# A change to a kernel

A Trainium2 kernel in raw Bass. Each change is traced through the code before it is run; then its result is given, and at the end why.

## The inputs

From the reference program:

~~~python
D_MODEL = 1024
BATCH = 1
SEQ = 256
DEPTH = 2
EPS = 1e-6
HG_HEADS = 4
HG_HEAD_DIM = 128
HG_DIM = HG_HEADS * HG_HEAD_DIM
GLA_HEADS = 4
GLA_DK = 64
GLA_DV = 128
GLA_KDIM = GLA_HEADS * GLA_DK
GLA_VDIM = GLA_HEADS * GLA_DV
GLA_RANK = 16
GLA_TAU = 16.0
LA_CHUNK = 64
NSA_HEADS = 8
NSA_KV_GROUPS = 2
NSA_REP = NSA_HEADS // NSA_KV_GROUPS
NSA_DH = 64
NSA_DIM = NSA_HEADS * NSA_DH
NSA_KV_DIM = NSA_KV_GROUPS * NSA_DH
CMP_STRIDE = 16
CMP_BLK = 2 * CMP_STRIDE
CMP_HID = 128
SLC_BLK = 64
N_SEL = 16
WIN = 512
Q_BLOCK = 128
ROPE_THETA = 500000.0
ROT_DIM = NSA_DH // 4
N_BRANCH = 3
FF_DIM = ((8 * D_MODEL // 3 + 255) // 256) * 256
IN_SPLITS = (HG_DIM, HG_DIM, HG_DIM, HG_DIM,
             GLA_KDIM, GLA_KDIM, GLA_VDIM, GLA_RANK, GLA_VDIM,
             NSA_DIM, NSA_KV_DIM, NSA_KV_DIM, NSA_KV_DIM, NSA_KV_DIM, NSA_KV_DIM, NSA_KV_DIM,
             3 * NSA_HEADS,
             N_BRANCH * D_MODEL)
IN_COLS = sum(IN_SPLITS)
CHUNK = 64
N_ODD = DEPTH // 2
def setup_inputs(seed=0):
    out = dict(first_inputs(seed))
    for name, value in second_inputs(seed + 1).items():
        if name != "x":
            out[name + "_2"] = value
    return out
def setup_inputs(seed=0):
    import zlib
    import numpy as np
    out = dict(_drawn_inputs(seed))
    spreads = {}
    factors = {'hg_lb': 2.908,
     'hg_norm_g': 4.204,
     'gla_norm_g': 3.474,
     'cmp_pos_k': 22.271,
     'pool_scale_2': 3.583,
     'rel_bias_2': 4.864,
     'ssm_conv_b_2': 5.849,
     'ssm_D_2': 3.702,
     'ssm_norm_w_2': 3.419,
     'moe_b_group_2': 17.644,
     'moe_b_expert_2': 22.626,
     'cmp_pos_v': 2.886,
     'norm2_g': 3.132}
    for name, (base, spread) in spreads.items():
        noise = np.random.default_rng([zlib.crc32(name.encode()), seed]).standard_normal(out[name].shape)
        drawn = base * np.exp(spread * noise) if base else spread * noise
        out[name] = __import__('jax').numpy.asarray(drawn.astype(out[name].dtype))
    for name, factor in factors.items():
        out[name] = (out[name] * factor).astype(out[name].dtype)
    return out
~~~

## The kernel

This version passes the check below. Parts that the changes do not touch are left out, as marked.

~~~python
import math
from contextlib import ExitStack
import numpy as np
import concourse.bass as bass
from concourse import mybir
ALU = mybir.AluOpType
ACT = mybir.ActivationFunctionType
F32 = mybir.dt.float32
U32 = mybir.dt.uint32
AX_X = mybir.AxisListType.X
P = 128
T = 256
TT = T // P
D = 1024
KD = D // P
DEPTH = 2
EPS = 1e-6
# ... lines 18 to 21 left out
RING = 4
# ... lines 23 to 28 left out
NSA_H, NSA_G, NSA_DH = 8, 2, 64
# ... lines 30 to 41 left out
SSM_IN = 2048
KS = SSM_IN // P
SSM_H, SSM_P, SSM_G, SSM_N, SSM_CONV = 32, 64, 8, 128, 4
KX = (SSM_IN + 2 * SSM_G * SSM_N) // P
E_G, E_PER = 4, 8
E_N = E_G * E_PER
# ... lines 48 to 84 left out
LAG = 5
# ... lines 86 to 158 left out
def constants():
# ... lines 160 to 163 left out
    ones = np.ones((P, P), np.float32)
# ... lines 165 to 167 left out
    for base in (0, NSA_DH):
# ... lines 169 to 176 left out
    for base in (0, NSA_DH):
# ... lines 178 to 200 left out
        self.sem, self.n, self.base = sem, 0, 0
# ... lines 202 to 204 left out
class InOrder:
    def __init__(self, eng, count):
        self.eng, self.count = eng, count
    def __call__(self, ins):
        ins.then_inc(self.count.sem, self.count.one())
        self.eng.wait_ge(self.count.sem, self.count.n)
# ... lines 211 to 213 left out
        self.unit_done, self.high_done, self.split = unit_done, high_done, split
# ... lines 215 to 224 left out
class Units:
    def __init__(self, ring, n):
        self.ring, self.first, self.n = ring, ring.place, n
        self.done0, self.split0, self.high0 = ring.unit_done.n, ring.split.n, ring.high_done.n
        self.turn = []
# ... lines 230 to 239 left out
    def done(self, i):
        return self.ring.unit_done.sem, self.done0 + i + 1
    def arrived(self, pe, i):
        pe.wait_ge(self.ring.split.sem, self.split0 - RING + i + 1)
        return self.halves(i)
    def halves(self, i):
        s = (self.first + i) % RING
        return self.ring.high[:, s, :], self.ring.low[:, s, :]
    def scalar(self, act, i):
        if self.more[i]:
            s = (self.first + i) % RING
            act.wait_ge(*self.done(i))
            act.wait_ge(self.ring.raw_full[s], 16 * self.turn[i])
            self.ring.round_high(act, s).then_inc(self.ring.high_done.sem, 1)
    def vector(self, dve, i):
        if self.more[i]:
            dve.wait_ge(self.ring.high_done.sem, self.high0 + i + 1)
            self.ring.take_low(dve, (self.first + i) % RING).then_inc(self.ring.split.sem, 1)
    def sync(self, sp, which=None):
        for i in range(self.n) if which is None else which:
            if self.load_more[i]:
                sp.wait_ge(self.ring.split.sem, self.split0 + i + 1)
                self.ring.load(sp, self.first + i + 2 * RING, (self.first + i) % RING)
def three_products(pe, out, stationary, moving, start, stop, **more):
    (sh, sl), (mh, ml) = stationary, moving
    pe.matmul(out, sh, mh, start=start, stop=False, **more)
    pe.matmul(out, sl, mh, start=False, stop=False, **more)
    return pe.matmul(out, sh, ml, start=False, stop=stop, **more)
class Product:
    def __init__(self, units, block0, tiles, kt, banks, token_major=False):
        self.units, self.block0, self.kt, self.banks, self.token_major = units, block0, kt, banks, token_major
        self.pairs = []
        for j in range((tiles + 1) // 2):
            last = block0 + min(2 * (j + 1), tiles) * kt - 1
# ... lines 274 to 286 left out
    def wait(self, eng, j):
        eng.wait_ge(*self.pairs[j][2])
# ... lines 289 to 291 left out
    def after_read(self, eng, j):
        eng.wait_ge(self.read(j), self.pairs[j][1] + 1)
    def tensor(self, pe, x, j, only=None, ready=None):
        b, before, done, tiles = self.pairs[j]
# ... lines 296 to 299 left out
        for m in range(tiles):
# ... lines 301 to 303 left out
            if self.token_major:
                for k in range(self.kt):
# ... lines 306 to 312 left out
                    if m == 1 and k % 4 == 3:
                        ins.then_inc(self.units.ring.unit_done.sem, 1)
                continue
            for k in range(self.kt):
# ... lines 317 to 323 left out
                if blk % BLOCKS == BLOCKS - 1:
                    ins.then_inc(self.units.ring.unit_done.sem, 1)
# ... lines 326 to 330 left out
        self.ps, self.read, self.done, self.first, self.n = ps, read, done, first, n
        self.reads, self.turn = [0] * n, 0
    def take(self):
        b = self.turn
        self.turn = (b + 1) % self.n
        self.reads[b] += 1
        return b
def hybrid_and_moe(nc, stream, const_in, par1_in, lb_in, par2_in, par3_in, ada_in, c_in, bias_in, x_in, out):
    with ExitStack() as everywhere:
# ... lines 340 to 342 left out
        def signal(name):
            counts.append(Count(sem(name)))
            return counts[-1]
# ... lines 346 to 355 left out
        ps = everywhere.enter_context(nc.psum_tensor("ps", [P, 8, BANK], F32))
# ... lines 357 to 361 left out
        xT = sb("xT", [P, KD, T])
# ... lines 363 to 366 left out
        mgain = sb("mgain", [P, 5, KD])
        sq = sb("sq", [P, KD, T])
        stat = sb("stat", [P, 4, T])
# ... lines 370 to 382 left out
        def P2(name):
            at, w = PAR2[name]
            return par2[:, at:at + w]
# ... lines 386 to 393 left out
        ident, ones = C("ident"), C("ones")
        ring = Ring(stream, raw, high, low, [sem(f"raw_full{i}") for i in range(RING)], signal("unit_done"),
                    signal("high_done"), signal("unit_split"))
        banks = Banks(ps, [sem(f"bank_read{i}") for i in range(4)], signal("bank_done"), 0, 4)
# ... lines 398 to 401 left out
        stored = sem("output_stored")
        dve_step, act_step, pool_step = signal("dve_step"), signal("act_step"), signal("pool_step")
        squares, summed, variance, deviation = (signal(n) for n in ("squares", "summed", "variance", "deviation"))
# ... lines 405 to 409 left out
        def new_block():
            for c in counts:
                c.base = c.n
            return nc.Block()
        def tell(ins, count):
            return ins.then_inc(count.sem, count.one())
        def first_loads(sp):
            for c in range(KD // 2):
                sp.dma_start(xT[:, 2 * c:2 * c + 2, :], x_in[:, 2 * c:2 * c + 2, :]).then_inc(x_loaded[c], 16)
# ... lines 419 to 439 left out
            act.dma_start(par3[:, :], par3_in).then_inc(late_loaded, 16)
        ring.loads = [1] * RING
# ... lines 442 to 451 stand in the diff
        def square_gained(act, c):
            for k in (2 * c, 2 * c + 1):
                ins = act.activation(gained(k), xT[:, k, :], ACT.Square, scale=P3("final_1")[:, k:k + 1])
            tell(ins, gained_squares)
        def add_gained(pe, c):
# ... lines 457 to 477 stand in the diff
                self.gain, self.shift, self.out = gain, shift, out
            def ready(self, pe, c):
                pe.wait_ge(norm_split.sem, norm_split.base + c + 1)
            def scalar(self, act):
                act.wait_ge(variance.sem, variance.base + 1)
                tell(act.activation(stat[:, 1, :], stat[:, 0, :], ACT.Sqrt), deviation)
                self.scalar_tiles(act)
            def scalar_tiles(self, act):
                done = InOrder(act, act_step)
                out = self.out
                for c in range(KD // 2):
                    act.wait_ge(norm_scaled.sem, norm_scaled.base + c + 1)
                    for m in (2 * c, 2 * c + 1):
                        ins = act.activation(out[:, m, :], out[:, m, :], ACT.Identity, bias=self.shift[:, m:m + 1])
# ... lines 492 to 496 left out
            def vector_tiles(self, dve):
# ... lines 498 to 508 left out
                dve.wait_ge(deviation.sem, deviation.base + 1)
# ... lines 510 to 515 left out
        class FirstNorm(Norm):
            def scalar(self, act):
                act.wait_ge(variance.sem, variance.base + 1)
                tell(act.activation(stat[:, 1, :], stat[:, 2, :], ACT.Sqrt), deviation)
                tell(act.activation(stat[:, 3, :], stat[:, 0, :], ACT.Sqrt), deviation)
                self.scalar_tiles(act)
# ... lines 522 to 527 left out
            def normed_x(self, dve, i):
                if i == 0:
                    dve.wait_ge(deviation.sem, deviation.base + 2)
# ... lines 531 to 544 left out
            def sync(self, sp):
                for i in range(self.n):
                    self.w.sync(sp, [i])
            def tensor(self, pe, j):
                self.prod.tensor(pe, self.x, j, None, self.ready if j == 0 else None)
            def unit(self, dve, i):
                self.w.vector(dve, i)
            def scalar(self, act, j):
                for i in self.prod.units_of(j):
                    self.w.scalar(act, i)
                self.prod.after_read(act, j)
# ... lines 556 to 568 left out
                def _(sp):
                    res.sync(sp)
                @block.tensor
                def _(pe):
                    for j in range(KD // 2):
                        res.prod.tensor(pe, res.x, j)
                        if j:
                            add_squares(pe, j - 1)
                    add_squares(pe, KD // 2 - 1)
                @block.scalar
                def _(act):
                    for j in range(KD // 2):
                        res.scalar(act, j)
                        square_tiles(act, j)
                @block.vector
                def _(dve):
                    for j in range(KD // 2):
                        units = list(res.prod.units_of(j))
                        for i in units[:-1]:
                            res.unit(dve, i)
                        res.add(dve, j)
                        res.unit(dve, units[-1])
# ... lines 591 to 593 left out
        class Entry:
# ... lines 595 to 598 left out
            def at(self, count, of, n):
                return count.sem, count.base + self.turn * of + n
            def halves(self, n):
# ... lines 602 to 641 left out
            def deviation(self, act):
                act.wait_ge(*self.at(variance, 1, 1))
                tell(act.activation(first_halves[:, 1, :], first_halves[:, 0, :], ACT.Sqrt), deviation)
            def column(self, dve):
                dve.wait_ge(*self.at(summed, 1, 1))
                tell(dve.tensor_scalar(first_halves[:, 0, :].unsqueeze(2), ps[:, 4:4 + TT, 0:1], 1.0 / D, EPS, ALU.mult, ALU.add), variance)
                dve.wait_ge(*self.at(deviation, 1, 1))
# ... lines 649 to 798 left out
            def sync(self, sp):
                for p in self.mine:
                    self.w.sync(sp, self.units(p))
            def tensor(self, pe, p, only=None):
                _, prod, j = self.pairs[p]
                prod.tensor(pe, h, j, only=only)
# ... lines 805 to 807 left out
            def scalar(self, act, p):
                name, prod, j = self.pairs[p]
                units = self.units(p)
                for i in units[:-1]:
                    self.w.scalar(act, i)
                if name in ("hq", "hog", "gog"):
                    dst = {"hq": hq, "hog": hog, "gog": gog}[name]
                    acc = prod.wait(act, j)
                    act.activation(dst[:, 2 * j:2 * j + 2, :], acc.rearrange("p (m t) -> p m t", m=2), ACT.Silu) \
                        .then_inc(prod.read(j), 1)
                self.w.scalar(act, units[-1])
# ... lines 819 to 864 left out
                def _(sp):
                    first_loads(sp)
                    proj.sync(sp)
                @block.tensor
                def _(pe):
                    entry.tensor(pe, None, lambda pe, j, x, only, ready: proj.early_tensor(pe, mine[j], x, only, ready))
                @block.scalar
                def _(act):
                    entry.scalar(act, None, lambda act, j: proj.early_scalar(act, mine[j]))
                @block.vector
                def _(dve):
                    entry.vector(dve, None, lambda dve, j: proj.early_vector(dve, mine[j], entry.row_twice()))
# ... lines 877 to 889 left out
                def _(sp):
                    proj.sync(sp)
                    sp.wait_ge(late_loaded, 16 * 4)
                @block.tensor
                def _(pe):
                    for p in mine:
                        proj.tensor(pe, p)
# ... lines 897 to 919 left out
                def _(act):
                    log_sigmoid_tail(act, dist, (to_act.sem, to_act.base + 1), to_dve)
                    proj.scalar(act, mine[0])
                    act.wait_ge(to_act.sem, to_act.base + 2)
                    act.activation(flat(hk[:, :, :]), flat(hk[:, :, :]), ACT.Exp)
                    log_sigmoid_tail(act, dist, (to_act.sem, to_act.base + 3), to_dve)
                    for p in mine[1:]:
                        proj.scalar(act, p)
# ... lines 928 to 931 left out
                def _(sp):
                    proj.sync(sp)
                @block.tensor
                def _(pe):
                    for t in range(TT):
                        ins = pe.transpose(ps[:, 4, t * 32:t * 32 + 24], glr[32:32 + 24, t * P:(t + 1) * P],
                                           ident[32:32 + 24, 32:32 + 24])
                    tell(ins, to_dve)
                    for p in mine:
                        proj.tensor(pe, p)
                    for m in range(2):
                        ins = pe.matmul(ps[:, 5, m * T:(m + 1) * T], P1("gla_w2", layer)[0:GLA_RANK, m * P:(m + 1) * P],
                                        glr[0:GLA_RANK, :], start=True, stop=True)
                    tell(ins, to_dve)
# ... lines 946 to 963 left out
                def _(act):
                    for p in mine:
                        proj.scalar(act, p)
                    log_sigmoid_tail(act, W[:, 2, 0:2 * T], (to_act.sem, to_act.base + 1), to_dve2)
        rstd_ready, rstd_spread, blocks_laid = signal("head_rstd_ready"), signal("head_rstd_spread"), signal("blocks_laid")
        def linear_attention(q, k, v, g, tiles, dk, gate, gain, branch, proj, plan, n_tail):
# ... lines 970 to 996 left out
            with new_block() as block:
                @block.sync
                def _(sp):
                    proj.sync(sp)
                @block.vector
                def _(dve):
# ... lines 1003 to 1008 left out
                    def halves(a, lv):
# ... lines 1010 to 1078 left out
                    dve.wait_ge(deviation.sem, deviation.base + 1)
# ... lines 1080 to 1094 left out
                def _(act):
# ... lines 1096 to 1117 left out
                    act.wait_ge(variance.sem, variance.base + 1)
# ... lines 1119 to 1182 left out
        def attention(block, items, q_of, k_of, add_of, weight_of, small, prob, turned, values, act_after,
# ... lines 1184 to 1186 left out
            def _(pe):
# ... lines 1188 to 1193 left out
                def turn(i):
# ... lines 1195 to 1278 left out
            def sync(self, sp, items=None):
                for p in self.mine if items is None else items:
                    w, i = self.units[p]
                    w.sync(sp, [i])
# ... lines 1283 to 1286 left out
            def tensor(self, pe, p):
                n, c = divmod(MIX_ORDER[p], 3)
                if c < 2:
                    self.gate[n].tensor(pe, h, 0, only=c)
                else:
                    b = n // (KD // 2)
                    self.branch[n].tensor(pe, (yh[:, b, :, :], yl[:, b, :, :]), 0)
            def scalar(self, act, p):
                n, c = divmod(MIX_ORDER[p], 3)
                w, i = self.units[p]
                if c == 1:
                    acc = self.gate[n].wait(act, 0)
                    if 2 <= n < AHEAD:
                        self.branch[n - 2].after_read(act, 0)
                    act.activation(self.sig(n), acc, ACT.Tanh, scale=0.5).then_inc(self.gate[n].read(0), 1)
                w.scalar(act, i)
# ... lines 1303 to 1332 left out
                def _(sp):
                    mix.sync(sp)
                @block.scalar
                def _(act):
                    for p in mine:
                        mix.scalar(act, p)
                @block.tensor
                def _(pe):
                    for j in range(4):
                        tell(pe.matmul(ps[:, 4 + j % 4, :], C("rot"), flat(qk[:, 2 * j:2 * j + 2, :]), start=True,
                                       stop=True), to_dve)
                    for p in mine:
                        mix.tensor(pe, p)
                @block.vector
                def _(dve):
                    done = InOrder(dve, dve_step)
                    cos, sin = (C(n).unsqueeze(1).broadcast_to([P, 2, T]) for n in ("cos", "sin"))
                    for j in range(4):
                        x = qk[:, 2 * j:2 * j + 2, :]
                        turned = W[:, j % 2, 0:BANK].rearrange("p (m t) -> p m t", m=2)
                        dve.wait_ge(to_dve.sem, to_dve.base + j + 1)
                        dve.tensor_tensor(turned, ps[:, 4 + j % 4, :].rearrange("p (m t) -> p m t", m=2), sin, ALU.mult)
                        done(dve.tensor_tensor(x, x, cos, ALU.mult))
                        done(dve.tensor_tensor(x, x, turned, ALU.add))
                    for p in mine:
                        mix.vector(dve, p)
        def compress(w, mix, turns):
# ... lines 1360 to 1363 left out
            mine, last = taken[:6], taken[6:]
            with new_block() as block:
                @block.sync
                def _(sp):
                    mix.sync(sp, mine)
                    w.sync(sp)
                    mix.sync(sp, last)
# ... lines 1371 to 1407 left out
                def _(pe):
                    for p in mine:
                        mix.tensor(pe, p)
                    for i in range(2):
                        pe.wait_ge(to_pe.sem, to_pe.base + i + 1)
                        halves = [w.arrived(pe, 2 * i + u) for u in range(2)]
                        for j in range(2 * BLOCKS):
# ... lines 1415 to 1418 left out
                            if j % BLOCKS == BLOCKS - 1:
                                ins.then_inc(ring.unit_done.sem, 1)
# ... lines 1421 to 1456 left out
        def compressed_probabilities(mix, turns):
# ... lines 1458 to 1463 left out
            with new_block() as block:
                @block.sync
                def _(sp):
                    mix.sync(sp)
# ... lines 1468 to 1483 left out
                def _(dve):
# ... lines 1485 to 1487 left out
                    pairs = pc.rearrange("p t (g h) n -> p t g h n", g=NSA_G)
# ... lines 1489 to 1511 left out
                def _(act):
                    act.wait_ge(to_act.sem, to_act.base + 1)
                    tell(act.activation(W[:, 1, 0:BANK], W[:, 1, 0:BANK], ACT.Exp, scale=NSA_DH ** -0.5), to_dve)
                    for p in mine:
                        mix.scalar(act, p)
# ... lines 1517 to 1553 left out
                def _(sp):
                    mix.sync(sp)
# ... lines 1556 to 1562 left out
        class Modulation:
# ... lines 1564 to 1568 left out
            def sync(self, sp, upto):
                if self.loads == 0:
                    sp.dma_start(self.c[:, :], c_in).then_inc(c_loaded, 16)
                for i in range(self.loads, min(upto + 2, self.n)):
                    self.loads = i + 1
                    if i >= 2:
                        sp.wait_ge(ada_used.sem, self.lo + i - 1)
                    sp.dma_start(self.rows[:, i % 2, :], ada_in[self.lo + i, :, :]).then_inc(ada_full[i % 2], 16)
            def scalar(self, act):
                act.wait_ge(c_loaded, 16 * (self.turn + 1))
                tell(act.activation(self.c[:, :], self.c[:, :], ACT.Silu), c_ready)
# ... lines 1580 to 1618 left out
                def _(sp):
                    mix.sync(sp)
                    out.sync(sp)
                    for i in range(w.n):
                        w.sync(sp, [i])
                        mods.sync(sp, rows(i // 4, i % 4))
                    down.sync(sp)
                    if proj is not None:
                        proj.sync(sp)
# ... lines 1628 to 1796 left out
        hT = sb("hT", [P, KD, T], adaln)
# ... lines 1798 to 1800 left out
        def shift(l, i):
            return mod[:, l, 24 * i:24 * i + 8]
# ... lines 1803 to 1873 left out
                def _(sp):
                    w.sync(sp)
                    sp.wait_ge(par2_loaded, 16)
                @block.tensor
                def _(pe):
                    for i, prod in enumerate(prods):
                        for j in range(2):
                            prod.tensor(pe, h, j, None, norm.ready if i == j == 0 else None)
# ... lines 1882 to 1898 left out
                def _(act):
                    act.dma_start(flat(bias[:, :, :]), bias_in).then_inc(bias_loaded, 16)
                    act.dma_start(par2[:, :], par2_in).then_inc(par2_loaded, 16)
                    norm.scalar(act)
                    for i in range(w.n):
                        w.scalar(act, i)
# ... lines 1905 to 1935 left out
                def _(sp):
                    side.w.sync(sp)
# ... lines 1938 to 1945 left out
        hidden_done, silu_done, product_step, weighed, hidden_high = (
            signal(n) for n in ("hidden_done", "silu_done", "silu_times_up", "hidden_weighed", "hidden_high"))
        PAIRS = 4
        def route(dve, l, between):
# ... lines 1950 to 1996 left out
            done(dve.reciprocal(share, share))
# ... lines 1998 to 2001 left out
            done(dve.tensor_tensor(weigh, weigh, weigh2, ALU.add))
            done(dve.tensor_tensor(weigh, weigh, wide(share, E_PER), ALU.mult))
# ... lines 2004 to 2010 stand in the diff
            comb = sb(f"combine_halves_{l}", [2 * E_N, T], moe, F32R)
            eye = sb(f"eye_{l}", [2 * E_N, E_N], moe, F32R)
            hid = sb(f"hidden_{l}", [P, PAIRS, 2, T], moe)
            hidh = sb(f"hidden_high_half_{l}", [P, PAIRS, 2, T], moe, F32R)
            hidl = sb(f"hidden_low_half_{l}", [P, PAIRS, 2, T], moe, F32R)
            up_at = lambda s: 2 * s + max(0, s - LAG)
# ... lines 2017 to 2022 stand in the diff
                @block.sync
                def _(sp):
                    for i in range(w.n):
# ... lines 2026 to 2031 stand in the diff
                        if s >= 2:
                            pe.wait_ge(product_step.sem, product_step.base + s - 1)
                        for m in range(2):
                            high_, low_ = w.arrived(pe, up_at(s) + m)
                            for k in range(KD):
                                if s == m == 0 and k % 2 == 0:
                                    norm.ready(pe, k // 2)
                                ins = three_products(pe, ps[:, s % 2, m * T:(m + 1) * T],
                                                     (high_[:, k * P:(k + 1) * P], low_[:, k * P:(k + 1) * P]),
                                                     (hh[:, k, :], hl[:, k, :]), k == 0, k == KD - 1)
                            ins.then_inc(ring.unit_done.sem, 1)
                    def down(j):
                        pe.wait_ge(hidden_done.sem, hidden_done.base + j // 2 + 1)
                        halves = w.arrived(pe, down_at(j))
                        x = (hidh[:, j // 2 % PAIRS, j % 2, :], hidl[:, j // 2 % PAIRS, j % 2, :])
# ... lines 2047 to 2050 left out
                        ins.then_inc(ring.unit_done.sem, 1)
# ... lines 2052 to 2059 left out
                    def logits_of():
                        for t in range(TT):
                            for k in range(KD):
                                ins = pe.matmul(ps[:, 2, t * RT:(t + 1) * RT], hT[:, k, t * P:(t + 1) * P],
                                                P2(f"router_{l}")[:, k * RT:(k + 1) * RT], start=(k == 0), stop=(k == KD - 1))
                        tell(ins, logits_done)
                    for s in range(E_N + LAG):
                        if s < E_N:
# ... lines 2068 to 2070 left out
                        if s == LAG - 2:
                            pe.wait_ge(combine_ready.sem, combine_ready.base + 1)
                            for t in range(TT):
                                ins = pe.transpose(ps[0:2 * E_N, 3, t * P:(t + 1) * P], combine[:, t, :], ident)
                            tell(ins, turned_back)
                        if s == LAG - 1:
# ... lines 2077 to 2088 stand in the diff
                        p = s // 2
                        act.wait_ge(*w.done(up_at(s) + 1))
                        if p >= PAIRS:
                            act.wait_ge(hidden_done.sem, hidden_done.base + p - PAIRS + 1)
                        tell(act.activation(hid[:, p % PAIRS, s % 2, :], ps[:, s % 2, 0:T], ACT.Silu), silu_done)
                    def round_hidden(p):
                        act.wait_ge(weighed.sem, weighed.base + p + 1)
                        if p >= PAIRS:
                            act.wait_ge(*w.done(down_at(2 * (p - PAIRS) + 1)))
                        tell(act.copy(hidh[:, p % PAIRS, :, :], hid[:, p % PAIRS, :, :]), hidden_high)
                    norm.scalar(act)
                    for i in range(2):
                        act.copy(eye[i * E_N:(i + 1) * E_N, :], ident[i * E_N:(i + 1) * E_N, i * E_N:(i + 1) * E_N])
# ... lines 2102 to 2105 left out
                    for s in range(E_N + LAG):
# ... lines 2107 to 2119 left out
                        if s == LAG - 2:
                            act.wait_ge(to_act2.sem, to_act2.base + 1)
                            tell(act.copy(comb[:, :], comb_t[:, :]), to_dve2)
                        if s > LAG and s % 2 == 0 and s <= E_N:
                            round_hidden(s // 2 - 1)
                        if s >= LAG:
                            w.scalar(act, down_at(s - LAG))
# ... lines 2127 to 2132 stand in the diff
                        dve.wait_ge(silu_done.sem, silu_done.base + s + 1)
                        h_ = hid[:, s // 2 % PAIRS, s % 2, :]
                        tell(dve.tensor_tensor(h_, h_, ps[:, s % 2, T:2 * T], ALU.mult), product_step)
                    def weigh(p):
                        dve.wait_ge(spread_done.sem, spread_done.base + p + 1)
                        dve.wait_ge(product_step.sem, product_step.base + 2 * p + 2)
                        h_ = hid[:, p % PAIRS, :, :]
                        tell(dve.tensor_tensor(h_, h_, ps[:, 2 + p % 2, :].rearrange("p (i t) -> p i t", i=2), ALU.mult),
                             weighed)
                    def rest_of_hidden(p):
                        dve.wait_ge(hidden_high.sem, hidden_high.base + p + 1)
                        tell(dve.tensor_tensor(hidl[:, p % PAIRS, :, :], hid[:, p % PAIRS, :, :],
                                               hidh[:, p % PAIRS, :, :].bitcast(F32), ALU.subtract), hidden_done)
# ... lines 2146 to 2165 left out
                    for s in range(LAG - 1, E_N + LAG):
                        if s == LAG:
# ... lines 2168 to 2171 left out
                        if s < E_N:
                            first_half(s)
                            second_half(s)
                        if s > LAG and s % 2 == 0 and s <= E_N:
                            weigh(s // 2 - 1)
                        if s >= LAG:
                            w.vector(dve, down_at(s - LAG))
                        if s > LAG and s % 2 == 0 and s <= E_N:
                            rest_of_hidden(s // 2 - 1)
                        if s >= LAG and mods is not None:
                            mods.vector(dve, rows(down_at(s - LAG)))
# ... lines 2183 to 2196 stand in the diff
                                "x_turned", "x_scaled", "decays_ready"))
        cb_done, cb_read, bc_done, exp_done, m_ready, y_done, y_read, gate_ready, gated_, rstd_done, spread_done, scaled, z_rounded, z_split = (
            signal(n) for n in ("cb_done", "cb_read", "decay_sums_done", "decay_ready", "weights_ready", "y_done",
                                "y_read", "z_tanh", "z_gated", "z_rstd", "z_spread", "z_scaled", "z_rounded", "z_split"))
        def mamba(norm):
# ... lines 2202 to 2205 left out
            xbc = sb("xbc", [P, KX, T], inner)
# ... lines 2207 to 2213 left out
            halves = sb("sums_halves", [2 * SSM_H, 3 * P], inner, F32R)
# ... lines 2215 to 2220 left out
            yt = stat[:, 0:2, :]
            rstd = sb("rstd", [P, 2, 2, TT, 2], inner)
            cv = sq[:, 0:4, :].rearrange("p (a b) t -> p a b t", a=2)
            w = ring.claim(2 * KS)
            prod = Product(w, 0, KX, KD, banks)
            wz = ring.claim(KS)
            prod_z = Product(wz, 0, KS, KD, z_banks)
            conv_w = P2("conv_w").rearrange("p (i c) -> p i c", i=SSM_CONV)
            rounds = [(c4, t) for c4 in range(KS // 4) for t in range(TT)]
            heads = BANK // SSM_P
            with new_block() as block:
# ... lines 2232 to 2237 stand in the diff
                        for t in range(TT):
                            for k in range(KD):
                                ins = pe.matmul(ps[:, 4, t * SSM_H:(t + 1) * SSM_H], hT[:, k, t * P:(t + 1) * P],
                                                P2("w_dt")[:, k * SSM_H:(k + 1) * SSM_H], start=(k == 0), stop=(k == KD - 1))
                        tell(ins, to_dve)
                    def running_sums():
                        pe.wait_ge(steps_ready.sem, steps_ready.base + 1)
                        pe.matmul(ps[:, 5, 0:SSM_H], C("upper", 0, P), a[:, 0, :], start=True, stop=True)
                        pe.matmul(ps[:, 5, SSM_H:2 * SSM_H], ones, a[:, 0, :], start=True, stop=False)
# ... lines 2247 to 2251 left out
                    def turn(c4):
# ... lines 2253 to 2262 left out
                    for j in range(KX // 2):
                        prod.tensor(pe, h, j, None, norm.ready if j == 0 else None)
                        if j == 0:
                            steps_product()
                        if j == 2:
# ... lines 2268 to 2273 stand in the diff
                    norm.vector(dve)
                    dve.tensor_scalar(ahead[:, :], C("upper", 0, P), 1.0, -NEG, ALU.subtract, ALU.mult)
                    w.vector(dve, 0)
                    dve.wait_ge(to_dve.sem, to_dve.base + 1)
                    for t in range(TT):
                        ins = dve.tensor_tensor(dt[:, t, :], ps[:, 4, t * SSM_H:(t + 1) * SSM_H], P2("dt_b"), ALU.add)
# ... lines 2280 to 2308 left out
                    for j in range(KX // 2):
# ... lines 2310 to 2316 left out
                        for s in range(1, SSM_CONV):
                            if s > 1:
                                done(ins)
                            for m in range(2):
                                ins = dve.scalar_tensor_tensor(
                                    buf[:, m, s:T], acc[:, m * T:(m + 1) * T - s],
                                    conv_w[:, SSM_CONV - 1 - s, 2 * j + m:2 * j + m + 1], buf[:, m, s:T],
# ... lines 2324 to 2330 stand in the diff
                        if j in (4, 6, 8, 10):
                            scale_x(j - 4)
                            scale_x(j - 3)
                @block.scalar
                def _(act):
                    norm.scalar(act)
# ... lines 2337 to 2341 left out
                    tell(act.activation(rate[:, :], P2("a_log"), ACT.Exp), to_dve2)
                    for j in range(KX // 2):
# ... lines 2344 to 2348 left out
                        for m in range(2):
                            ins = act.activation(cv[:, j % 2, m, :], acc[:, m * T:(m + 1) * T], ACT.Copy,
# ... lines 2351 to 2356 stand in the diff
                            ins = act.activation(xbc[:, c, :], cv[:, j % 2, m, :], ACT.Silu,
                                                 bias=P2("conv_b")[:, c:c + 1])
                        tell(ins, x_ready)
                        if j == 3:
                            act.wait_ge(sums_read.sem, sums_read.base + 1)
                            tell(act.copy(halves[:, :], sums[:, :]), decays_ready)
            per = SSM_H // SSM_G
            sqz = sq[:, 0:4, :].rearrange("p (g m) t -> p g m t", g=2)
            spare = [hT[:, 2 * i:2 * i + 2, :] for i in range(4)] + [sq[:, 4 + 2 * i:6 + 2 * i, :] for i in range(2)]
            z = lambda g: spare[g % 6]
            sums_at = ps[:, 5, 0:TT * SSM_G].rearrange("p (t g) -> p t g", t=TT)
# ... lines 2368 to 2374 stand in the diff
                        if g:
                            pe.wait_ge(cb_read.sem, cb_read.base + g)
# ... lines 2377 to 2379 left out
                    def running_sum(h):
# ... lines 2381 to 2383 left out
                        pe.matmul(o[:, 0:3 * P], one, halves[:, :], start=True, stop=False)
# ... lines 2385 to 2395 left out
                    def variances(b):
                        if b:
                            pe.wait_ge(scaled.sem, scaled.base + b)
                        for g in (2 * b, 2 * b + 1):
                            pe.wait_ge(squares.sem, squares.base + g + 1)
                            for t in range(TT):
                                for m in range(2):
                                    ins = pe.matmul(sums_at[:, t, g:g + 1], sqz[:, g % 2, m, t * P:(t + 1) * P],
                                                    ones[:, 0:1], start=(m == 0), stop=(m == 1))
# ... lines 2405 to 2411 left out
                                                start=True, stop=True)
                        tell(ins, spread_done)
# ... lines 2414 to 2421 stand in the diff
                            if (hd + 2) % per == 0:
                                group((hd + 2) // per)
                            running_sum(hd + 2)
                        outputs(hd)
                        if i == 1 and g + 1 < SSM_G:
                            prod_z.tensor(pe, h, g + 1, only=0)
                        if i == 3 and g + 1 < SSM_G:
                            prod_z.tensor(pe, h, g + 1, only=1)
# ... lines 2430 to 2437 left out
                def _(dve):
# ... lines 2439 to 2447 left out
                    def silu_z(g):
                        acc = prod_z.wait(dve, g)
# ... lines 2450 to 2452 left out
                        ins.then_inc(prod_z.read(g), 1)
# ... lines 2454 to 2466 left out
                    def reciprocals(b):
                        dve.wait_ge(deviation.sem, deviation.base + b + 1)
# ... lines 2469 to 2517 left out
                def _(act):
# ... lines 2519 to 2526 left out
                    def tanh_z(g):
                        acc = prod_z.wait(act, g)
# ... lines 2529 to 2536 left out
                    def deviations(b):
                        act.wait_ge(variance.sem, variance.base + b + 1)
                        tell(act.activation(rstd[:, b % 2, 0, :, :], rstd[:, b % 2, 0, :, :], ACT.Sqrt), deviation)
# ... lines 2540 to 2543 left out
                    for hd in range(SSM_H):
# ... lines 2545 to 2551 stand in the diff
                            wz.scalar(act, 2 * g + 2)
                        if i == 1 and g:
                            wz.scalar(act, 2 * g + 1)
# ... lines 2555 to 2566 left out
            residual_product(Residual(16, KS, (zh, zl), gate(1, 0)))
            mb.close()
# ... lines 2569 to 2581 stand in the diff
           mix_w_in_2, pool_w_2, pool_scale_2, rel_bias_2, mix_w_out_2, ssm_w_in_2, ssm_conv_w_2,
           ssm_conv_b_2, ssm_dt_bias_2, ssm_A_log_2, ssm_D_2, ssm_norm_w_2, ssm_w_out_2, moe_w_group_2,
# ... lines 2584 to 2595 left out
    units += [feature(mix[:, 512:1536]), token_major_units(mix[:, 1536:]), feature(mix[:, :512]), feature(mix_w_out_2[0]), moe_units(A(moe_w1_2[0]), A(moe_w3_2[0]), A(moe_w2_2[0])),
              feature(ssm[:, SSM_IN:SSM_IN + KX * P]), feature(ssm[:, :SSM_IN]), feature(ssm_w_out_2[0]),
# ... lines 2598 to 2634 left out
~~~

## The check

Each version is built for the chip and then run in the instruction-level simulator with its race detector on. The run must end, and the outputs must be finite and agree with the reference within bounds. A version can fail by a data race, a semaphore race, a deadlock, NaN or inf, wrong values, a read of memory that it has not written, or a refusal by the build. The simulator fills memory that was never written with NaN and refuses most reads of bytes that still belong to an earlier tile.

## Change 1, to the kernel above

~~~diff
--- before.py
+++ after.py
@@ -442,10 +442,11 @@
         ring.high_done.n = ring.split.n = RING
         def square_tiles(act, c):
             tell(act.activation(sq[:, 2 * c:2 * c + 2, :], xT[:, 2 * c:2 * c + 2, :], ACT.Square), squares)
-        def add_squares(pe, c, turn=0):
+        def add_squares(pe, c, turn=0, bank=4):
             pe.wait_ge(squares.sem, squares.base + turn * KD // 2 + c + 1)
             for k in (2 * c, 2 * c + 1):
-                pe.matmul(ps[:, 4, 0:T], ones, sq[:, k, :], start=(k == 0), stop=(k == KD - 1))
+                ins = pe.matmul(ps[:, bank, 0:T], ones, sq[:, k, :], start=(k == 0), stop=(k == KD - 1))
+            return ins
         gained_squares = signal("gained_squares")
         def gained(k):
             return (hf, hq)[k // 4][:, k % 4, :]
@@ -457,21 +458,6 @@
             pe.wait_ge(gained_squares.sem, gained_squares.base + c + 1)
             for k in (2 * c, 2 * c + 1):
                 pe.matmul(ps[:, 5, 0:T], ones, gained(k), start=(k == 0), stop=(k == KD - 1))
-        def rms_norm(gain):
-            with new_block() as block:
-                @block.scalar
-                def _(act):
-                    act.wait_ge(variance.sem, variance.base + 1)
-                    tell(act.activation(stat[:, 1, :], stat[:, 0, :], ACT.Sqrt), deviation)
-                @block.vector
-                def _(dve):
-                    done = InOrder(dve, dve_step)
-                    tell(dve.tensor_scalar(stat[:, 0, :], ps[:, 4, 0:T], 1.0 / D, EPS, ALU.mult, ALU.add), variance)
-                    dve.wait_ge(deviation.sem, deviation.base + 1)
-                    done(dve.reciprocal(stat[:, 2, :], stat[:, 1, :]))
-                    for k in range(KD):
-                        dve.scalar_tensor_tensor(xT[:, k, :], xT[:, k, :], gain[:, k:k + 1], stat[:, 2, :],
-                                                 ALU.mult, ALU.mult)
         norm_scaled, norm_rounded, norm_split = (signal(n) for n in ("norm_scaled", "norm_rounded", "norm_split"))
         class Norm:
             def __init__(self, gain, shift, out):
@@ -2004,7 +1990,7 @@
             done(dve.tensor_tensor(chosen, ghot.unsqueeze(3).broadcast_to([P, TT, E_G, E_PER]),
                                    weigh.unsqueeze(2).broadcast_to([P, TT, E_G, E_PER]), ALU.mult))
             tell(dve.tensor_copy(combine[:, :, E_N:2 * E_N], combine[:, :, 0:E_N]), combine_ready)
-        def mixture(l, norm):
+        def mixture(l, norm, last=False):
             w = ring.claim(3 * E_N)
             moe = ExitStack()
             comb_t = sb(f"combine_t_{l}", [2 * E_N, T], moe)
@@ -2017,6 +2003,7 @@
             down_at = lambda j: 2 * min(j + LAG + 1, E_N) + j
             gate_of = gate(l, 1)
             mods = Modulation(DEPTH, ADA, ADA, moe) if l == 0 else None
+            by_tile = range(E_N - RING, E_N) if last else ()
             def rows(i):
                 return min(max((i - 11) * ADA // 80, 0), ADA)
             with new_block() as block:
@@ -2026,6 +2013,11 @@
                         w.sync(sp, [i])
                         if mods is not None:
                             mods.sync(sp, rows(i))
+                    if last:
+                        for c in range(KD // 2):
+                            sp.wait_ge(out_scaled.sem, out_scaled.base + c + 1)
+                            sp.dma_start(out[:, 2 * c:2 * c + 2, :], xT[:, 2 * c:2 * c + 2, :]).then_inc(stored, 16)
+                        sp.wait_ge(stored, 16 * KD // 2)
                 @block.tensor
                 def _(pe):
                     def up(s):
@@ -2077,12 +2069,30 @@
                             pe.wait_ge(to_pe.sem, to_pe.base + 1)
                             spread(0)
                             spread(1)
-                        if s >= LAG:
+                        if s >= LAG and s - LAG not in by_tile:
                             down(s - LAG)
                             if s < E_N and s % 2:
                                 spread(s // 2)
-                    for c in range(KD // 2):
-                        add_squares(pe, c)
+                    if not last:
+                        for c in range(KD // 2):
+                            add_squares(pe, c)
+                    else:
+                        pe.wait_ge(hidden_done.sem, hidden_done.base + E_N // 2)
+                        for c in range(KD // 2):
+                            for j in by_tile:
+                                halves = w.arrived(pe, down_at(j))
+                                x = (hidh[:, j // 2 % PAIRS, j % 2, :], hidl[:, j // 2 % PAIRS, j % 2, :])
+                                for m in (2 * c, 2 * c + 1):
+                                    ins = three_products(pe, ps[:, 4 + c, m % 2 * T:(m % 2 + 1) * T],
+                                                         [a[:, m * P:(m + 1) * P] for a in halves], x,
+                                                         False, j == E_N - 1, skip_group_check=True)
+                                if c == KD // 2 - 1:
+                                    ins.then_inc(ring.unit_done.sem, 1)
+                            if c < KD // 2 - 1:
+                                tell(ins, tiles_done)
+                            if c:
+                                add_squares(pe, c - 1, bank=2)
+                        tell(add_squares(pe, KD // 2 - 1, bank=2), final_summed)
                 @block.scalar
                 def _(act):
                     def silu(s):
@@ -2127,6 +2137,10 @@
                     for c in range(KD // 2):
                         act.wait_ge(mixed_in.sem, mixed_in.base + c + 1)
                         square_tiles(act, c)
+                    if last:
+                        act.activation(stat[:, 3, 0:1], ones[:, 0:1], ACT.Sqrt)
+                        act.wait_ge(variance.sem, variance.base + 2)
+                        tell(act.activation(stat[:, 1, :], stat[:, 0, :], ACT.Sqrt), deviation)
                 @block.vector
                 def _(dve):
                     def product(s):
@@ -2183,14 +2197,31 @@
                     if mods is not None:
                         mods.finish(dve, 1)
                         modulated_gains(dve, 1)
-                    dve.wait_ge(*w.done(3 * E_N - 1))
+                    if not last:
+                        dve.wait_ge(*w.done(3 * E_N - 1))
                     for m in range(KD):
+                        if last and m == KD - 2:
+                            dve.wait_ge(*w.done(3 * E_N - 1))
+                        elif last and m % 2 == 0:
+                            dve.wait_ge(tiles_done.sem, tiles_done.base + m // 2 + 1)
                         ins = dve.scalar_tensor_tensor(xT[:, m, :], ps[:, 4 + m // 2, m % 2 * T:(m % 2 + 1) * T],
                                                        gate_of[:, m:m + 1], xT[:, m, :], ALU.mult, ALU.add)
                         if m % 2:
                             tell(ins, mixed_in)
+                    if last:
+                        done = InOrder(dve, dve_step)
+                        dve.wait_ge(final_summed.sem, final_summed.base + 1)
+                        tell(dve.tensor_scalar(stat[:, 0, :], ps[:, 2, 0:T], 1.0 / D, EPS, ALU.mult, ALU.add), variance)
+                        dve.wait_ge(deviation.sem, deviation.base + 2)
+                        done(dve.reciprocal(stat[:, 2, :], stat[:, 1, :]))
+                        for k in range(KD):
+                            ins = dve.scalar_tensor_tensor(xT[:, k, :], xT[:, k, :], P2("final")[:, k:k + 1], stat[:, 2, :],
+                                                           ALU.mult, ALU.mult)
+                            if k % 2:
+                                tell(ins, out_scaled)
             moe.close()
         mixed_in = signal("mixture_added")
+        tiles_done, final_summed, out_scaled = (signal(n) for n in ("last_tiles_done", "final_squares_summed", "output_scaled"))
         z_banks = Banks(ps, [sem(f"z_bank_read{i}") for i in range(2)], banks.done, 0, 2)
         steps_ready, sums_done, sums_read, x_ready, x_turned, x_scaled, decays_ready = (
             signal(n) for n in ("time_steps_ready", "running_sums_done", "running_sums_read", "convolved",
@@ -2232,6 +2263,7 @@
                 @block.sync
                 def _(sp):
                     w.sync(sp)
+                    wz.sync(sp, [0])
                 @block.tensor
                 def _(pe):
                     def steps_product():
@@ -2268,6 +2300,9 @@
                             running_sums()
                         if j in (3, 5, 7, 9):
                             turn((j - 3) // 2)
+                    prod.after_read(pe, max(j for j in range(KX // 2) if prod.pairs[j][0] == prod_z.pairs[0][0]))
+                    for m in range(2):
+                        prod_z.tensor(pe, h, 0, only=m)
                 @block.vector
                 def _(dve):
                     done = InOrder(dve, dve_step)
@@ -2324,7 +2359,7 @@
                                     ALU.mult, ALU.add)
                         ins.then_inc(prod.read(j), 1)
                         w.vector(dve, 2 * j + 1)
-                        if j == 3:
+                        if j == 2:
                             keep_sums()
                         if j == 3:
                             rest_of_sums()
@@ -2351,6 +2386,8 @@
                                                  scale=conv_w[:, SSM_CONV - 1, 2 * j + m:2 * j + m + 1])
                         tell(ins, gate_ready)
                         w.scalar(act, 2 * j + 1)
+                        if j == KX // 2 - 1:
+                            wz.scalar(act, 0)
                         prod.after_read(act, j)
                         for m in range(2):
                             c = 2 * j + m
@@ -2368,7 +2405,7 @@
             with new_block() as block:
                 @block.sync
                 def _(sp):
-                    wz.sync(sp)
+                    wz.sync(sp, range(1, wz.n))
                 @block.tensor
                 def _(pe):
                     def group(g):
@@ -2414,8 +2451,6 @@
                     group(0)
                     running_sum(0)
                     running_sum(1)
-                    prod_z.tensor(pe, h, 0, only=0)
-                    prod_z.tensor(pe, h, 0, only=1)
                     for hd in range(SSM_H):
                         g, i = divmod(hd, per)
                         if hd + 2 < SSM_H:
@@ -2545,7 +2580,6 @@
                         g, i = divmod(hd, per)
                         exponentials(hd)
                         if hd == 1:
-                            wz.scalar(act, 0)
                             wz.scalar(act, 1)
                             tanh_z(0)
                         if i == 3 and g + 1 < SSM_G:
@@ -2569,13 +2603,7 @@
         pool_and_chunk_attention(FirstNorm(mgain[:, 4, :], shift(0, 0), sq))
         mixture(0, Norm(mgain[:, 1, :], shift(0, 1), hT))
         mamba(Norm(mgain[:, 2, :], shift(1, 0), hT))
-        mixture(1, Norm(mgain[:, 3, :], shift(1, 1), hT))
-        rms_norm(P2("final"))
-        with new_block() as block:
-            @block.sync
-            def _(sp):
-                sp.dma_start(out, xT[:, :, :]).then_inc(stored, 16)
-                sp.wait_ge(stored, 16)
+        mixture(1, Norm(mgain[:, 3, :], shift(1, 1), hT), last=True)
 def kernel(x, norm1_g, w_in, hg_lb, hg_norm_g, gla_w2, gla_b, gla_norm_g, cmp_pos_k, cmp_pos_v,
            cmp_w1_k, cmp_w2_k, cmp_w1_v, cmp_w2_v, w_br_hg, w_br_gla, w_br_nsa, w_out, norm2_g,
            w_ffn_gate, w_ffn_up, w_ffn_down, final_norm_g, c_2, ada_w_2, ada_b_2, norm1_w_2, norm2_w_2,
~~~

### Trace

1. Hunks in order.
- `add_squares` gains `bank=4` and returns its last matmul. It touches `ps` bank 4 or 2.
- `rms_norm` is removed (`stat`, `xT`, `variance`, `deviation`).
- `mixture` gains `last`, and `by_tile = range(28, 32)` when last.
- SP in the last mixture waits `out_scaled` and stores four slices, with `stored` to 64.
- PE defers downs 28..31, runs them tile by tile into banks 4..7, and tells `tiles_done` and `final_summed`. Squares go to bank 2.
- ACT adds a one-column Sqrt into `stat[:, 3, 0:1]`, then the final Sqrt at `variance` base+2.
- DVE adds on `tiles_done`, normalises `xT` and tells `out_scaled`. Three signals are new.
- `mamba` block one: SP adds `wz.sync(sp, [0])`, PE adds product z 0, DVE runs `keep_sums()` at j==2, ACT adds `wz.scalar(act, 0)` at j==15.
- `mamba` block two: SP syncs `range(1, wz.n)`, PE loses product z 0, ACT loses `wz.scalar(act, 0)`.
- The tail calls `mixture(1, ..., last=True)` and drops two blocks.

2. Deferred downs: are the weights and hidden halves still held? `down_at(28) = 2*min(34, 32)+28 = 92`, and `down_at(31) = 95`. Four units fill four ring slots. They are the last units of the stream, so nothing should overwrite them, though the lines that set `more` are left out. Pairs 14 and 15 sit in `hidh` slots 2 and 3, and no pair 16 exists. `round_hidden(15)` waits `w.done(down_at(23))`, where `down_at(23) = 2*29+23 = 81`, a down that still runs in the main loop. `hidden_done` reaches base+16 because `rest_of_hidden(15)` runs at s=32. `arrived` for units 92..95 needs the splits by `w.vector` of 88..91, whose units are up(31) (88, 89), down 26 (90) and down 27 (91), all issued before the deferred part. `unit_done` is raised once per j at c==3, four in total, so `w.done(95)` is met.

3. PE/DVE/ACT cycle at the tail: c=0 tells `tiles_done` 1. c=1 fills bank 5, tells 2, then `add_squares(0)` waits `squares` 1. That needs `mixed_in` 1, which DVE gives from bank 4 after `tiles_done` 1. The last trip c=3 raises `unit_done`, DVE handles m=6 and 7, ACT squares tile 3, and PE finishes. No cycle is present. DVE reads bank 4+c only after PE has finished it, so no bank is shared at once.

4. Bank 2 for squares: could a spread still be read there? Spread 14 uses bank 2, and `weigh(14)` reads it. PE waits `hidden_done` 16, which follows `rest_of_hidden(15)`, which waits `hidden_high` 16. `round_hidden(15)` waits `weighed` 16, so DVE has passed `weigh(14)` and `weigh(15)`. `start=(k == 0)` clears the bits of bank 2, as the Trainium skill (PSUM) states for `first_mm`. The suspicion closes.

5. Final norm: the block's norm uses `variance` and `deviation` base+1, the tail base+2. The one-column Sqrt reads `ones` and comes after all `mixed_in` waits, far past the norm's use of `stat`. `done(dve.reciprocal(...))` puts a semaphore wait before `stat[:, 2, :]` is read, which matters because the Trainium skill (VectorE) says its DRAIN does not make a same-engine read-after-write safe. `xT` is rewritten only after `final_summed`, which follows all of ACT's squares. `out_scaled` reaches 4, and four DMAs of 16 give 64 = `16 * KD // 2`. This part closes.

6. `keep_sums()` at j==2: PE calls `running_sums()` after product 2 and DVE gets there after releasing bank j=2, so PE has what it needs of that product. Its own waits are left out. The printed order shows no cycle.

7. Product z 0 in block one: PE waits `prod.after_read` for the last product pair on its bank. If that pair were j=15, DVE would need `gate_ready` 16, which ACT tells before `w.scalar(act, 31)` and `wz.scalar(act, 0)`. DVE then raises `prod.read(15)` before `w.vector(dve, 31)`. PE proceeds, unit z 0 becomes done, and ACT passes. Does `arrived` hold for z units 0 and 1? They are split by `w.vector` of units 28 and 29 of 32. That closes.

8. `wz.sync(sp, [0])` in block one: which increment meets its wait? `sync` executes
`sp.wait_ge(self.ring.split.sem, self.split0 + i + 1)`.
With i=0 that is `split0 + 1`. `arrived` shows unit i itself is split at `split0 - RING + i + 1`, so `split0 + 1` is the split of z unit 4. `vector(dve, i)` produces it:
`self.ring.take_low(dve, ...).then_inc(self.ring.split.sem, 1)`, at i=0, so `wz.vector(dve, 0)` is needed.
Block one's `w.vector(dve, 0..31)` brings the semaphore only to `split0` of `wz`, which is `w.split0 + 32`. One increment is missing.

9. Could `wz.vector(dve, 0)` already be in the omitted lines of block one? It begins with `dve.wait_ge(self.ring.high_done.sem, self.high0 + i + 1)`. Before the change, the `high_done` increment for it came only from `wz.scalar(act, 0)` under `if hd == 1:` in block two, the line this diff deletes. A `wz.vector(dve, 0)` in block one would have hung the passing version if blocks are joined. The DVE hunk of block one changes only `if j == 3:` to `if j == 2:`, so the call stays in block two.

10. Are blocks joined, so that SP's wait cannot be met by block two? The removed `rms_norm` read `ps[:, 4, 0:T]` on DVE as its first action with no wait on PE's `add_squares`, and the old last block stored `xT` with no wait on DVE. Both rely on the end of the block before, which points to every engine being joined there. So DVE cannot reach block two while SP sits in block one.

11. Is the wait skipped by `if self.load_more[i]`? It guards loading ring place `first + 0 + 2*RING`, that is z unit 8. `wz = ring.claim(KS)` has 16 units, with more claimed afterwards, so that unit exists and the wait is issued.

12. Forecast: mixture 0 runs as before and mamba block one is met next. SP waits for the split of z unit 4, DVE would make it only in block two, and block two cannot start until SP leaves. This stop holds on every schedule. The final-norm changes are never reached and looked sound.

Verdict before the run: it deadlocks (chance of passing: 5 in 100).

### Result

The version deadlocked.

~~~text
DeadlockException: Deadlock detected!
simulate(): machine quiescent with 5 timeline(s) still parked — deadlock:
  Core 0: PL waits for ACT, ACT waits for PL.
  Core 0: PL is stuck at I-21212 (EventSemaphore): barrier_Pool_Activation_PE_DVE_SP_gather (Sem96) is 3 and must be >= 4. ACT I-22404 (Drain, just after kernel.py:2578) would add 1, but comes 169 instructions after I-21204, where ACT is stuck; 12 more instructions would add to it.
  Core 0: ACT is stuck at I-21204 (EventSemaphore, just before kernel.py:2559): barrier_Pool_Activation_PE_DVE_SP_release (Sem97) is 0 and must be >= 1. PL I-21213 (EventSemaphore) would add 4, but comes 1 instruction after I-21212, where PL is stuck; 3 more instructions would add to it.
  Core 0: SP is stuck at I-19731 (DMACopy, kernel.py:217): unit_split (Sem106) is 466 and must be >= 467. DVE I-21905 (TensorTensor, kernel.py:221) would add 1, but comes 6 instructions after I-21208, where DVE is stuck; 123 more instructions would add to it.
  Core 0: PE is stuck at I-21206 (EventSemaphore, just before kernel.py:2415): barrier_Pool_Activation_PE_DVE_SP_release (Sem97) is 0 and must be >= 1. PL I-21213 (EventSemaphore) would add 4, but comes 1 instruction after I-21212, where PL is stuck; 3 more instructions would add to it.
  Core 0: DVE is stuck at I-21208 (EventSemaphore, just before kernel.py:2479): barrier_Pool_Activation_PE_DVE_SP_release (Sem97) is 0 and must be >= 1. PL I-21213 (EventSemaphore) would add 4, but comes 1 instruction after I-21212, where PL is stuck; 3 more instructions would add to it.
~~~

## Trying a fix

Step 8 found it: SP's stop at `unit_split` 466 of 467 is the wait of `wz.sync(sp, [0])`, and DVE I-21905 is the missing `take_low`, behind the barrier. SP alone withholds the gather's fourth count. Waiting in block two suffices; adding a split in block one would repeat the existing one.

~~~diff
--- before.py
+++ after.py
@@ -2264,5 +2264,4 @@
                 def _(sp):
                     w.sync(sp)
-                    wz.sync(sp, [0])
                 @block.tensor
                 def _(pe):
@@ -2406,5 +2405,5 @@
                 @block.sync
                 def _(sp):
-                    wz.sync(sp, range(1, wz.n))
+                    wz.sync(sp)
                 @block.tensor
                 def _(pe):
~~~

SP now leaves block one after `w.sync(sp)`, and the wait for 467 shares block two with its DVE producer. Load order is unchanged. `wz.scalar(act, 0)` stays early: it reads z unit 4, already requested by `w.sync` at i=28. PE, ACT and DVE had already reached the barrier, so block one's other waits close. The risk is the never-reached last mixture, chiefly its deferred downs and bank 2 sums, whose counts look consistent. Chance of passing: 88 in 100.

The patched version passed the check.

The run confirms the cause: with the whole `wz.sync(sp)` back in block two the check passes, in the simulator, not on a chip. The patch cures the fault and adds no further order. It gives up the request for z unit 8 in block one, which was never made there; the early z product stays. That a split added in block one "would repeat the existing one" rests on a left-out `wz.vector` call.

## Why change 1 failed

Blocks are joined by an all-engine barrier, so a wait cannot be met by an increment that an engine makes in a later block. The rule comes from the message's parked barrier waits and the code of step 10. Before the change, `wz.sync(sp)` stood whole in the second block, where SP and DVE run together. By the same barrier and semaphore program, a chip would hang too; not run.

The trace in hindsight. The forecast was right. Steps 8 and 10 decided it, and both hold. Step 11 rightly ruled out the guard.

Recounted: `down_at(28)` = 92, `down_at(23)` = 81, units 88 to 91, and a `stored` total of 64 all hold. Step 7 rested on a conditional bank ("If that pair were j=15") and on DVE lines left out, step 6 on waits left out, step 9 on a `wz.vector` call that is not printed, and step 2 on the lines that set `more`.

The patched version keeps the early z product, `keep_sums()` at j == 2 and the reworked last mixture, and passed with them together, so those doubts are settled as far as the simulator checks.

To carry over. When a call that waits is moved into an earlier block, compute the semaphore value that its wait needs and find the block that makes that increment. If the increment comes only after an all-engine barrier that the waiting engine has yet to reach, the wait can never be met.
